# A change to a kernel

A Trainium2 kernel in raw Bass. Each change is traced through the code before it is run; then its result is given, and at the end why.

## The inputs

From the reference program:

~~~python
D_MODEL = 1024
BATCH = 1
SEQ = 256
DEPTH = 2
CHUNK = 64
Q_BLOCK = 128
ROPE_THETA = 500000.0
HEAD_DIM = 64
MLA_HEADS = 8
DIFF_HEADS = 4
FOX_HEADS = 4
D_MIX = (MLA_HEADS + DIFF_HEADS + FOX_HEADS) * HEAD_DIM
MLA_Q_RANK = 384
MLA_KV_RANK = 256
MLA_NOPE = 64
MLA_ROPE = 32
MLA_V = HEAD_DIM
DIFF_QK = HEAD_DIM // 2
DIFF_V = HEAD_DIM
DIFF_ROT = DIFF_QK // 4
DIFF_W = DIFF_HEADS * HEAD_DIM
FOX_W = FOX_HEADS * HEAD_DIM
IN_SPLITS = (MLA_Q_RANK, MLA_KV_RANK, MLA_ROPE,
             DIFF_W, DIFF_W, DIFF_W,
             FOX_W, FOX_W, FOX_W, FOX_HEADS)
IN_COLS = MLA_Q_RANK + MLA_KV_RANK + MLA_ROPE + 3 * DIFF_W + 3 * FOX_W + FOX_HEADS
N_EXPERTS = 16
N_GROUPS = 4
GROUP_SIZE = N_EXPERTS // N_GROUPS
TOP_K = 2
D_EXPERT = 512
DEEPNORM_ALPHA = (2 * DEPTH) ** 0.25
DEEPNORM_BETA = (8 * DEPTH) ** -0.25
LN_EPS = 1e-5
RMS_EPS = 1e-6
NEG_INF = -1e30
F32 = jnp.float32
DEPTH_2 = 1
QBLK = 128
EPS = 1e-6
REC_HEADS = 4
REC_DK = 128
REC_DV = 128
ATT_HEADS = 8
def setup_inputs(seed=0):
    out = dict(first_inputs(seed))
    for name, value in second_inputs(seed + 1).items():
        if name != "x":
            out[name + "_2"] = value
    return out
def setup_inputs(seed=0):
    import zlib
    import numpy as np
    out = dict(_drawn_inputs(seed))
    spreads = {}
    factors = {'mla_q_norm_g': 8.0,
     'mla_kv_norm_g': 3.451,
     'diff_lam_k1': 3.684,
     'diff_subln_g': 2.792,
     'norm1_g_2': 3.137,
     'norm2_g_2': 5.682,
     'lb_logits_2': 6.311,
     'rec_out_g_2': 8.0,
     'q_norm_g_2': 8.0,
     'k_norm_g_2': 8.0,
     'idx_k_norm_g_2': 3.944,
     'idx_k_norm_b_2': 5.08,
     'attn_out_g_2': 8.0,
     'b_rg_2': 6.687,
     'b_re_2': 8.0}
    for name, (base, spread) in spreads.items():
        noise = np.random.default_rng([zlib.crc32(name.encode()), seed]).standard_normal(out[name].shape)
        drawn = base * np.exp(spread * noise) if base else spread * noise
        out[name] = jnp.asarray(drawn.astype(out[name].dtype))
    for name, factor in factors.items():
        out[name] = (out[name] * factor).astype(out[name].dtype)
    return out
~~~

## The kernel

This version passes the check below. Parts that the changes do not touch are left out, as marked.

~~~python
from contextlib import ExitStack, contextmanager
import math
import numpy as np
import concourse.bass as bass
from concourse import mybir
F32 = mybir.dt.float32
I32 = mybir.dt.int32
U32 = mybir.dt.uint32
ALU = mybir.AluOpType
ACT = mybir.ActivationFunctionType
AX = mybir.AxisListType.X
P = 128
SEQ = 256
TILES = SEQ // P
D = 1024
DC = D // P
DEPTH = 2
# ... lines 18 to 29 left out
REC_HEADS, REC_D = 4, 128
TOPK = 64
BUCKETS = 32
# ... lines 33 to 38 stand in the diff
TAB = {}
_at = 0
# ... lines 41 to 47 stand in the diff
def tables():
    tab = np.zeros((P, TAB_N), np.float32)
    def put(name, value):
        a, n = TAB[name]
        tab[:, a:a + n] = np.asarray(value, np.float32).reshape(P, n)
# ... lines 53 to 68 left out
    size = (2 ** np.arange(LEVELS - 1))[None, :, None]
    pair = (s // (2 * size) == t // (2 * size)) & (s // size % 2 == 0) & (t // size % 2 == 1)
    put("level_mask", np.concatenate([pair, (s == t)], axis=1))
# ... lines 72 to 78 stand in the diff
    rel = np.arange(-(SEQ - 1), SEQ)
    half, exact, far = BUCKETS // 2, BUCKETS // 4, 128
    n = np.abs(rel)
# ... lines 82 to 88 left out
class Ring:
    def __init__(self, tensor, landed, unit_used, sources):
        self.tensor, self.landed, self.unit_used, self.sources = tensor, landed, unit_used, sources
        self.sent = 0
        self.used = 0
# ... lines 94 to 96 left out
    def landings(self, n):
        return 16 * sum(s is not None for s in self.sources[n % SLOTS:n + 1:SLOTS])
    def after(self, n):
        n += 1
        while n < len(self.sources) and self.sources[n] is None:
            n += 1
        return n
    def feed(self, sp, consumed):
        while self.sent < min(len(self.sources), consumed + SLOTS):
            n = self.sent
            source = self.sources[n]
            if source is not None:
                if n >= SLOTS:
                    sp.wait_ge(self.unit_used, n - SLOTS + 1)
                sp.dma_start(self.view(n, source.shape[1]), source).then_inc(self.landed[n % SLOTS], 16)
            self.sent += 1
def build(nc, a, scratch, outs, stop=None):
    ctx = ExitStack()
    with ctx:
        def sb(name, shape, dt=F32):
            return ctx.enter_context(nc.sbuf_tensor(name, shape, dt))
        ring_mem = sb("ring", [P, SLOTS, SLOT])
        tab = sb("tab", [P, TAB_N])
# ... lines 120 to 131 stand in the diff
            return tab[:, at:at + n]
        ident, upto, before, ones = (table(x) for x in ("ident", "upto", "before", "ones"))
        def region(at, *dims):
# ... lines 135 to 144 left out
        def unit(w, chunks, lo, hi):
            sources.append(w.rearrange("(c p) n -> p c n", p=P)[:, :, lo:hi])
            return len(sources) - 1
        def cut(w, chunks, cols, width):
            return [unit(w, chunks, x, min(x + width, cols)) for x in range(0, cols, width)]
        def expert_units(gate, up, down):
# ... lines 151 to 160 stand in the diff
            plan.append({
                "in": cut(a["w_in"][l], DC, IN1, 512),
                "uq": cut(a["mla_w_uq"][l], 3, 768, 768),
# ... lines 164 to 173 left out
        landed = [ctx.enter_context(nc.semaphore(f"landed{i}")) for i in range(SLOTS)]
        unit_used = ctx.enter_context(nc.semaphore("unit_used"))
        ring = Ring(ring_mem, landed, unit_used, sources)
        @contextmanager
        def stage(*names):
            with ExitStack() as s:
                sems = [s.enter_context(nc.semaphore(x)) for x in names]
                with nc.Block(no_gpsimd_drain=True) as block:
                    yield sems, block
                for x in sems:
                    nc.sync.sem_clear(x)
        class Chain:
            def __init__(self, eng, sem):
                self.eng, self.sem, self.n = eng, sem, 0
            def __call__(self, ins):
                ins.then_inc(self.sem, 1)
                self.n += 1
                self.eng.wait_ge(self.sem, self.n)
        V, S, G, T = nc.vector, nc.scalar, nc.gpsimd, nc.tensor
        def bc(x, dims, at):
            return x.unsqueeze(at).broadcast_to(tuple(dims))
        def load_stage(pairs):
            with stage("loaded") as ((loaded,), block):
                @block.scalar
                def _(act):
                    with nc.allow_non_contiguous_dma("small vectors, once"):
                        for dst, src in pairs:
                            act.dma_start(dst, src).then_inc(loaded, 16)
                    act.wait_ge(loaded, 16 * len(pairs))
        def every(x, n):
            return x.rearrange("(o n) -> o n", o=1).broadcast_to((P, n))
        def turn_stage(src, n, rows, dst):
            banks = (n + 1) // 2
            with stage("turned", "act_copied", "dve_copied") as ((turned, act_copied, dve_copied), block):
                @block.tensor
                def _(pe):
                    for b in range(banks):
                        if b >= BANKS:
                            pe.wait_ge((act_copied, dve_copied)[b % 2], (b - BANKS) // 2 + 1)
                        for i in range(2 * b, min(2 * b + 2, n)):
                            for t in range(TILES):
                                at = (i % 2) * SEQ + t * P
                                last = T.transpose(ps[0:rows, b % BANKS, at:at + P], src(t, i), ident)
                        last.then_inc(turned, 1)
                def copy(eng, b, sem, op):
                    i, m = 2 * b, min(2, n - 2 * b)
                    eng.wait_ge(turned, b + 1)
                    op(dst[0:rows, i:i + m, :], ps[0:rows, b % BANKS, 0:m * SEQ]
                       .rearrange("p (i t) -> p i t", i=m)).then_inc(sem, 1)
                @block.scalar
                def _(act):
                    for b in range(0, banks, 2):
                        copy(act, b, act_copied, lambda o, i: S.activation(o, i, ACT.Copy))
                @block.vector
                def _(dve):
# ... lines 229 to 240 stand in the diff
                        w = ring.view(u, chunks)
                        pe.wait_ge(ring.landed[u % SLOTS], ring.landings(u))
                        for t in range(TILES):
                            if i >= BANKS // 2:
                                pe.wait_ge(copied[t], i - BANKS // 2 + 1)
                            for c in range(chunks):
# ... lines 247 to 260 stand in the diff
                    copy(act, 0, lambda o, i: S.activation(o, i, ACT.Copy))
                @block.vector
                def _(dve):
                    copy(dve, 1, V.tensor_copy)
# ... lines 265 to 286 left out
                def _(act):
                    act.wait_ge(moment, 1)
                    S.activation(small[:, 30:32], small[:, 28:30], ACT.Sqrt).then_inc(rooted, 1)
# ... lines 290 to 307 left out
                def _(act):
                    for i, (x, *_) in enumerate(jobs):
                        g = x.shape[1]
                        act.wait_ge(moment, i + 1)
                        S.activation(small[:, 64:64 + g], small[:, 32:32 + g], ACT.Sqrt).then_inc(rooted, 1)
        def attend_stage(heads, dh, qT, kT, value, scale, bias, out, prob, probT, combine=None):
# ... lines 314 to 380 left out
                def _(dve):
                    program(Chain(dve, chain))
# ... lines 383 to 424 left out
        with stage("start") as ((start,), block):
            @block.sync
            def _(sp):
                sp.dma_start(h[:, :, :], a["x"][0].rearrange("(t p) n -> p t n", p=P)).then_inc(start, 16)
                ring.feed(sp, 0)
                sp.wait_ge(start, 48)
            @block.scalar
            def _(act):
                act.dma_start(tab[:, :], a["tab"]).then_inc(start, 16)
                with nc.allow_non_contiguous_dma("256 positions"):
                    act.dma_start(positions_i[:, :], a["positions"].rearrange("o (t p) -> p (o t)", p=P))\
                        .then_inc(start, 16)
# ... lines 437 to 439 left out
        with stage("sines") as ((sines,), block):
            @block.scalar
            def _(act):
                S.activation(trig[:, :, :, :], ang, ACT.Sin).then_inc(sines, 1)
        def finish_here():
            with stage("store") as ((store,), block):
                @block.sync
# ... lines 447 to 453 stand in the diff
                def _(pe):
                    for t in range(TILES):
                        for c in range(DC):
                            last = T.matmul(ps[:, t, 0:n], hT[:, c, t * P:(t + 1) * P], w[:, c, :],
                                            start=c == 0, stop=c == DC - 1)
                    last.then_inc(done, 1)
                    pe.wait_ge(done, 1)
        def top2(link, x, t_room):
            vals, hot = t_room[:, 0:8], t_room[:, 8:40].rearrange("p (j e) -> p j e", j=2)
            link(V.max(vals, x))
# ... lines 464 to 470 stand in the diff
            link(V.memset(pad[:, 4:8], -3e38))
            link(V.tensor_copy(pad[:, 0:4], x4))
# ... lines 473 to 475 left out
            link(V.tensor_scalar(room[:, 20:24], table("iota")[:, 0:4], room[:, 16:17], None, ALU.is_equal))
# ... lines 477 to 483 left out
        def route1(link):
            router_b = par_at(PAR1, "router_b")
            for t in range(TILES):
                score, biased = small[:, 16 * t:16 * t + 16], small[:, 32:48]
# ... lines 488 to 490 left out
                hi = small[:, 48:56].rearrange("p (g e) -> p g e", g=4)
                lo = small[:, 56:64].rearrange("p (g e) -> p g e", g=4)
# ... lines 493 to 496 left out
                link(V.tensor_reduce(small[:, 72:76], lo, AX, ALU.max))
                link(V.tensor_tensor(small[:, 68:72], small[:, 68:72], small[:, 72:76], ALU.max))
                link(V.tensor_tensor(small[:, 64:68], small[:, 64:68], small[:, 68:72], ALU.add))
# ... lines 500 to 607 stand in the diff
        sources_of[plan[DEPTH]["experts"]] = (a["w1_2"][0], a["w3_2"][0], a["w2_2"][0])
        def turn_h():
            turn_stage(lambda t, c: h[:, t, c * P:(c + 1) * P], DC, P, hT)
# ... lines 611 to 617 left out
        for l in range(DEPTH):
# ... lines 619 to 689 left out
                def _(act):
                    act.wait_ge(asked, 1)
                    S.activation(small[:, 194:196], small[:, 192:194], ACT.Exp).then_inc(answered, 1)
# ... lines 693 to 726 left out
                def _(act):
                    act.wait_ge(asked, 1)
                    S.activation(e, n, ACT.Exp).then_inc(answered, 1)
                    act.wait_ge(answered, 1)
                    S.activation(e, e, ACT.Ln, bias=1.0).then_inc(answered, 1)
            with stage("summed", "chain") as ((summed, chain), block):
                @block.tensor
                def _(pe):
# ... lines 735 to 737 left out
                    for i in range(FOX_HEADS):
# ... lines 739 to 742 left out
                        T.matmul(row[:, P:SEQ], f[1], upto, start=False, stop=True).then_inc(summed, 1)
# ... lines 744 to 764 left out
            rw = region(0, DC, N_EXPERTS)
            load_stage([(rw, a["router_w"].rearrange("(c p) e -> p c e", p=P))])
            router_stage(rw, N_EXPERTS)
            with stage("scores") as ((scores,), block):
                @block.scalar
                def _(act):
# ... lines 771 to 777 stand in the diff
                return
        plan2 = plan[DEPTH]
        PAR2 = {"norm_g": (0, D), "mod_a": (1024, D), "rec_g": (2048, 512), "att_g": (2560, 512), "q_g": (3072, 64),
                "k_g": (3136, 64), "idx_g": (3200, 64), "idx_b": (3264, 64), "route_b": (3328, 20),
                "room": (3400, 1720)}
        p2 = lambda name: par_at(PAR2, name)
# ... lines 784 to 787 left out
        load_stage([(p2("norm_g"), every(a["norm1_g_2"][0], D)), (p2("rec_g"), every(a["rec_out_g_2"][0], 512)),
                    (p2("att_g"), every(a["attn_out_g_2"][0], 512)), (p2("q_g"), every(a["q_norm_g_2"][0], 64)),
                    (p2("k_g"), every(a["k_norm_g_2"][0], 64)), (p2("idx_g"), every(a["idx_k_norm_g_2"][0], 64)),
                    (p2("idx_b"), every(a["idx_k_norm_b_2"][0], 64)),
                    (p2("route_b")[:, 0:4], every(a["b_rg_2"][0], 4)),
# ... lines 793 to 800 stand in the diff
            @block.sync
            def _(sp):
                ring.feed(sp, ring.after(units[-1]))
            @block.tensor
            def _(pe):
                pe.wait_ge(cond_done, 1)
                for i, u in enumerate(units):
                    w = ring.view(u, DC)
                    pe.wait_ge(landed[u % SLOTS], ring.landings(u))
                    if i >= BANKS:
                        pe.wait_ge(added, i - BANKS + 1)
# ... lines 812 to 825 stand in the diff
            rms_stage([(h[:, t, :].unsqueeze(1), out[:, t, :].unsqueeze(1), 1e-6, [gain.unsqueeze(1)])
                       for t in range(TILES)], squares)
# ... lines 828 to 832 left out
        u_rows = region(6 * D, TILES, D)
        with stage("kept") as ((kept,), block):
            @block.sync
            def _(sp):
                sp.dma_start(scratch["mod"].rearrange("(o n) -> o n", o=1), mod[0:1, 2 * D:6 * D]).then_inc(kept, 16)
                sp.wait_ge(kept, 16)
# ... lines 839 to 942 left out
            def _(act):
                S.activation(z[:, :, 1536:2048], z[:, :, 1536:2048], ACT.Silu).then_inc(gated, 1)
# ... lines 945 to 954 left out
            def _(pe):
                for i in range(HEADS):
                    T.matmul(ps[:, i, :], rel[:, i:i + 1].broadcast_to((BUCKETS, P)), buckets,
                             start=True, stop=True).then_inc(spread_rows, 1)
            @block.scalar
            def _(act):
                for i in range(HEADS):
                    act.wait_ge(spread_rows, i + 1)
                    S.activation(bias_rows[:, i, :], ps[:, i, :], ACT.Copy).then_inc(copied_rows, 1)
# ... lines 964 to 997 left out
            def _(act):
                act.wait_ge(moment, 1)
                S.activation(small[:, 22:24], small[:, 20:22], ACT.Sqrt).then_inc(rooted, 1)
# ... lines 1001 to 1004 left out
            def _(pe):
                for t in range(TILES):
                    for i in range(HEADS):
                        last = T.matmul(ps[:, 4 * t + i // 2, (i % 2) * SEQ:(i % 2 + 1) * SEQ],
                                        iqT[0:HD, i, t * P:(t + 1) * P], ikT[0:HD, 0, :], start=True, stop=True)
                    last.then_inc(scored, 1)
# ... lines 1011 to 1044 left out
        def add_gated(gate, rows):
            def program(link):
                for t in range(TILES):
# ... lines 1048 to 1061 stand in the diff
            base = 288
            @block.scalar
            def _(act):
                for t in range(TILES):
                    act.wait_ge(asked, 2 * t + 1)
                    S.activation(small[:, 24:28], small[:, 20:24], ACT.Exp).then_inc(answered, 1)
                    act.wait_ge(asked, 2 * t + 2)
                    S.activation(small[:, 29:30], small[:, 28:29], ACT.Exp).then_inc(answered, 1)
            @block.vector
            def _(dve):
                link = Chain(dve, chain)
                for t in range(TILES):
# ... lines 1074 to 1079 left out
                    vals, hot = top2(link, small[:, 112:128], small[:, 160:224])
                    V.tensor_tensor(small[:, 28:29], vals[:, 1:2], vals[:, 0:1], ALU.subtract).then_inc(asked, 1)
                    dve.wait_ge(answered, 2 * t + 2)
                    link(V.tensor_reduce(small[:, 30:31], small[:, 24:28], AX, ALU.add))
                    link(V.tensor_scalar(small[:, 31:32], small[:, 29:30], 1.0, None, ALU.add))
                    link(V.tensor_tensor(small[:, 32:33], small[:, 30:31], small[:, 31:32], ALU.mult))
# ... lines 1086 to 1094 stand in the diff
    import numpy as _np
    import concourse.bacc as _bacc
    from concourse import mybir as _mybir
# ... lines 1098 to 1103 left out
    for name, value in given.items():
        value = _np.ascontiguousarray(value)
# ... lines 1106 to 1109 left out
    scratch = {n: nc.dram_tensor(f"scratch_{n}", s, F32, kind="Internal").ap() for n, s in SCRATCH.items()}
# ... lines 1111 to 1113 left out
~~~

## The check

Each version is built for the chip and then run in the instruction-level simulator with its race detector on. The run must end, and the outputs must be finite and agree with the reference within bounds. A version can fail by a data race, a semaphore race, a deadlock, NaN or inf, wrong values, a read of memory that it has not written, or a refusal by the build. The simulator fills memory that was never written with NaN and refuses most reads of bytes that still belong to an earlier tile. The race detector takes semaphore waits and drains, with what follows from them, as order. Queue order serves between TensorE's matmuls and transposes, except in the row-tile case below; on another engine it does not order a compute instruction's write after an earlier compute instruction's read, whatever the distance. It also counts as data races, when nothing orders them, two engines on one PSUM bank and 32-partition quadrant, reads included; two matmuls from different row tiles of one tiling mode into one bank and quadrant; and two Pool instructions in which different Q7 cores both read or both write the same 16 partitions, the cores being counted from each operand's start partition. A wait on an engine's compute instruction covers its earlier compute instructions. Most reads of SBUF or PSUM bytes last written under another tensor's name are refused, padding included.

## Change 1, to the kernel above

~~~diff
--- before.py
+++ after.py
@@ -33,6 +33,9 @@
 LEVELS = 8
 N_EXPERTS, N_GROUPS, D_EXPERT = 16, 4, 512
 EC = D_EXPERT // P
+PAIRS = N_EXPERTS // 2
+PADDED = N_EXPERTS + 2
+CAP = 64
 SLOT = 4096
 SLOTS = 6
 BANKS, BANK = 8, 512
@@ -41,7 +44,7 @@
 for _name, _n in (("ident", P), ("upto", P), ("before", P), ("ones", P), ("chunk_mask", TILES * SEQ),
                   ("causal_mask", TILES * SEQ), ("spans", LEVELS * P), ("last_span", P),
                   ("level_mask", LEVELS * P), ("freq_mla", MLA_ROPE // 2), ("freq_diff", DIFF_ROT // 2),
-                  ("iota", N_EXPERTS)):
+                  ("iota", CAP)):
     TAB[_name] = (_at, _n)
     _at += _n
 TAB_N = _at
@@ -72,7 +75,7 @@
     f = lambda n: np.float32(THETA) ** (-np.arange(0, n, 2, dtype=np.float32) / np.float32(n))
     put("freq_mla", np.broadcast_to(f(MLA_ROPE), (P, MLA_ROPE // 2)))
     put("freq_diff", np.broadcast_to(f(DIFF_ROT), (P, DIFF_ROT // 2)))
-    put("iota", np.broadcast_to(np.arange(N_EXPERTS), (P, N_EXPERTS)))
+    put("iota", np.broadcast_to(np.arange(CAP), (P, CAP)))
     return tab
 SCRATCH = {"mod": (4 * D,), "bias_rows": (HEADS * P * 2 * SEQ + 2 * SEQ,)}
 def bucket_table():
@@ -120,12 +123,13 @@
         h = sb("h", [P, TILES, D])
         hT = sb("hT", [P, DC, SEQ])
         par = sb("par", [P, 5120])
-        ARENA = 15000
+        ARENA = 14900
         arena = sb("arena", [P, ARENA])
         trig = sb("trig", [P, TILES, 2, 20])
         positions_i = sb("positions_i", [P, TILES], I32)
         small = sb("small", [P, 512])
         index = sb("index", [P, 16], U32)
+        crowded = sb("crowded", [P, 1], I32)
         ps = ctx.enter_context(nc.psum_tensor("ps", [P, BANKS, BANK], F32))
         def table(name):
             at, n = TAB[name]
@@ -151,10 +155,10 @@
             while len(sources) % SLOTS:
                 sources.append(None)
             first = len(sources)
-            for e in range(N_EXPERTS):
-                unit(gate[e], DC, 0, D_EXPERT)
-                unit(up[e], DC, 0, D_EXPERT)
-                unit(down[e], EC, 0, D)
+            for pair in range(PAIRS):
+                for w in (gate, up, down):
+                    for e in (2 * pair, 2 * pair + 1):
+                        unit(w[e], DC if w is not down else EC, 0, w.shape[2])
             return first
         plan = []
         for l in range(DEPTH):
@@ -229,12 +233,20 @@
                     for b in range(1, banks, 2):
                         copy(dve, b, dve_copied, V.tensor_copy)
         def project_stage(xT, chunks, jobs):
-            last_job = {u: i for i, (u, *_) in enumerate(jobs)}
             with stage("group_done", "act_copied", "dve_copied") as ((group_done, act_copied, dve_copied), block):
                 copied = (act_copied, dve_copied)
+                signals, n = {}, 0
+                for i, (u, *_) in enumerate(jobs):
+                    for t in range(TILES):
+                        if t == TILES - 1 and (i + 1 == len(jobs) or jobs[i + 1][0] != u):
+                            signals[i, t] = (ring.unit_used, ring.after(u), ring.after(u) - ring.used)
+                            ring.used = ring.after(u)
+                        else:
+                            n += 1
+                            signals[i, t] = (group_done, n, 1)
                 @block.sync
                 def _(sp):
-                    ring.feed(sp, ring.after(jobs[-1][0]))
+                    ring.feed(sp, ring.used)
                 @block.tensor
                 def _(pe):
                     for i, (u, lo, width, _) in enumerate(jobs):
@@ -247,14 +259,12 @@
                                 last = T.matmul(ps[:, (TILES * i + t) % BANKS, 0:width],
                                                 xT[:, c, t * P:(t + 1) * P], w[:, c, lo:lo + width],
                                                 start=c == 0, stop=c == chunks - 1)
-                            last.then_inc(group_done, 1)
-                        if last_job[u] == i:
-                            pe.wait_ge(group_done, TILES * (i + 1))
-                            pe.sem_inc(ring.unit_used, ring.after(u) - ring.used)
-                            ring.used = ring.after(u)
+                            sem, _, by = signals[i, t]
+                            last.then_inc(sem, by)
                 def copy(eng, t, op):
                     for i, (_, _, width, dst) in enumerate(jobs):
-                        eng.wait_ge(group_done, TILES * i + t + 1)
+                        sem, value, _ = signals[i, t]
+                        eng.wait_ge(sem, value)
                         op(dst(t), ps[:, (TILES * i + t) % BANKS, 0:width]).then_inc(copied[t], 1)
                 @block.scalar
                 def _(act):
@@ -447,7 +457,8 @@
                 def _(sp):
                     sp.dma_start(outs[0].rearrange("(t p) n -> p t n", p=P), h[:, :, :]).then_inc(store, 16)
                     sp.wait_ge(store, 16)
-        gates = small[:, 448:448 + TILES * N_EXPERTS].rearrange("p (t e) -> p t e", t=TILES)
+        gates = small[:, 400:400 + TILES * PADDED].rearrange("p (t e) -> p t e", t=TILES)
+        place = small[:, 440:440 + TILES * PADDED].rearrange("p (t e) -> p t e", t=TILES)
         def router_stage(w, n):
             with stage("done") as ((done,), block):
                 @block.tensor
@@ -464,7 +475,7 @@
             link(V.max_index(index[:, 0:8], vals, x))
             link(V.tensor_copy(t_room[:, 40:48], index[:, 0:8]))
             for j in range(2):
-                link(V.tensor_scalar(hot[:, j, :], table("iota"), t_room[:, 40 + j:41 + j], None, ALU.is_equal))
+                link(V.tensor_scalar(hot[:, j, :], table("iota")[:, 0:N_EXPERTS], t_room[:, 40 + j:41 + j], None, ALU.is_equal))
             return vals, hot
         def first_of_groups(link, x4, room):
             pad, vals = room[:, 0:8], room[:, 8:16]
@@ -500,108 +511,233 @@
                 group, _ = first_of_groups(link, small[:, 64:68], small[:, 80:112])
                 keep_group(link, small[:, 112:128], biased, group, small[:, 128:160])
                 _, hot = top2(link, small[:, 112:128], small[:, 160:224])
-                g = gates[:, t, :]
-                link(V.tensor_tensor(small[:, 224:240], hot[:, 0, :], hot[:, 1, :], ALU.add))
-                link(V.tensor_tensor(small[:, 240:256], small[:, 224:240], score, ALU.mult))
+                g = gates[:, t, 0:N_EXPERTS]
+                link(V.tensor_tensor(place[:, t, 0:N_EXPERTS], hot[:, 0, :], hot[:, 1, :], ALU.add))
+                link(V.tensor_tensor(small[:, 240:256], place[:, t, 0:N_EXPERTS], score, ALU.mult))
                 link(V.tensor_reduce(small[:, 256:257], small[:, 240:256], AX, ALU.add))
                 link(V.reciprocal(small[:, 257:258], small[:, 256:257]))
                 link(V.tensor_scalar(g, small[:, 240:256], small[:, 257:258], None, ALU.mult))
-        def experts_stage(first):
+        def place_stage():
+            with stage("counted", "chain") as ((counted, chain), block):
+                chosen = [place[:, t, 0:N_EXPERTS] for t in range(TILES)]
+                @block.tensor
+                def _(pe):
+                    pe.wait_ge(chain, 2)
+                    T.matmul(ps[:, 0, 0:16], before, chosen[0], start=True, stop=True)
+                    T.matmul(ps[:, 1, 0:16], ones, chosen[0], start=True, stop=False)
+                    T.matmul(ps[:, 1, 0:16], before, chosen[1], start=False, stop=True)
+                    T.matmul(ps[:, 2, 0:16], ones, chosen[0], start=True, stop=False)
+                    T.matmul(ps[:, 2, 0:16], ones, chosen[1], start=False, stop=True).then_inc(counted, 1)
+                @block.vector
+                def _(dve):
+                    link = Chain(dve, chain)
+                    link(V.memset(place[:, :, N_EXPERTS:], 0.0))
+                    link(V.memset(gates[:, :, N_EXPERTS:], 0.0))
+                    dve.wait_ge(counted, 1)
+                    for t in range(TILES):
+                        link(V.scalar_tensor_tensor(chosen[t], ps[:, t, 0:16], 1.0, chosen[t], ALU.add, ALU.mult))
+                    link(V.tensor_scalar(place[:, :, :], place[:, :, :], -1.0, None, ALU.add))
+                    link(V.tensor_reduce(small[:, 0:1], ps[:, 2, 0:16], AX, ALU.max))
+                    link(V.tensor_scalar(crowded[:, :], small[:, 0:1], float(CAP), None, ALU.is_gt))
+        def experts_stage(first, tokens):
             y = arena[:, 0:TILES * D].rearrange("p (t n) -> p t n", t=TILES)
             at = TILES * D
-            sig, act_rows = region(at, 2, 512), region(at + 1024, 2, 512)
-            actT = region(at + 2048, 2, EC, P)
-            names = ("gu_done", "sig_done", "rows_done", "turned", "copied", "down_done", "cleared")
-            base = first
-            with stage(*names) as ((gu_done, sig_done, rows_done, turned, copied, down_done, cleared), block):
-                pairs = N_EXPERTS // 2
-                here = [ring.landings(first + j) for j in range(SLOTS)]
-                assert ring.used == first
-                ring.used = first + 3 * N_EXPERTS
+            sig, rows = region(at, 512), region(at + 512, 512)
+            actT = region(at + 1024, EC, P)
+            picked = region(at + 1536, DC, P)
+            sel = region(at + 2560, TILES, 2, CAP)
+            sel_gate = region(at + 2816, TILES, 2, CAP)
+            selT = region(at + 3072, TILES * P)
+            out_rows = region(at + 3328, D)
+            zeros = region(at + 4352, P + 512)
+            flat = lambda x: x.rearrange("p e s -> p (e s)")
+            W = [ring_mem[:, j, :].rearrange("p (c w) -> p c w", c=DC if j < 4 else EC) for j in range(SLOTS)]
+            here = [ring.landings(first + j) for j in range(SLOTS)]
+            assert ring.used == first
+            ring.used = first + 3 * N_EXPERTS
+            mats = sources_of[first]
+            names = ("cleared", "sel_done", "sel_gate_done", "gathered", "picked_lo", "picked_hi", "sig_done",
+                     "rows_done", "turned", "actT_done", "selT_done", "down_lo", "out_lo", "out_hi", "scattered",
+                     "gu_done", "d_sig", "d_rows", "d_turned", "d_actT", "d_down", "y_copied")
+            with stage(*names) as (sems, block):
+                (cleared, sel_done, sel_gate_done, gathered, picked_lo, picked_hi, sig_done, rows_done, turned,
+                 actT_done, selT_done, down_lo, out_lo, out_hi, scattered,
+                 gu_done, d_sig, d_rows, d_turned, d_actT, d_down, y_copied) = sems
+                def is_crowded(eng):
+                    return eng.value_load(crowded[0:1, 0:1], min_val=0, max_val=1) > 0
                 @block.sync
                 def _(sp):
                     ring.feed(sp, first)
                     assert ring.sent == first + SLOTS
-                    with sp.Fori(1, pairs) as i:
+                    with sp.Fori(1, PAIRS) as i:
                         for j in range(SLOTS):
-                            mat = (sources_of[first][j % 3])
-                            e = j // 3
-                            sp.wait_ge(unit_used, i * SLOTS + (first - SLOTS + j + 1))
-                            w = mat[bass.ds(2 * i + e, 1)].rearrange("o (c p) n -> p (o c) n", p=P)
-                            c = w.shape[1]
-                            dst = ring_mem[:, j, :].rearrange("p (c w) -> p c w", c=c)
-                            sp.dma_start(dst, w).then_inc(landed[j], 16)
+                            w = mats[j // 2][bass.ds(2 * i + j % 2, 1)].rearrange("o (c p) n -> p (o c) n", p=P)
+                            sp.wait_ge(unit_used, i * SLOTS + (first - SLOTS + 2 * (j // 2) + 2))
+                            sp.dma_start(W[j], w).then_inc(landed[j], 16)
                     ring.sent = first + 3 * N_EXPERTS
                     ring.feed(sp, first + 3 * N_EXPERTS)
                 @block.tensor
                 def _(pe):
                     pe.wait_ge(cleared, 1)
                     for b in range(4):
-                        T.matmul(ps[:, b, :], sig[:, 0, 0:P], sig[:, 0, :], start=True, stop=True)
-                    with pe.Fori(0, pairs) as i:
-                        for e in range(2):
+                        T.matmul(ps[:, b, :], zeros[:, 0:P], zeros[:, P:], start=True, stop=True)
+                    def gather(half):
+                        for c in range(4 * half, 4 * half + 4):
                             for t in range(TILES):
-                                n = 2 * e + t
-                                for m in range(2):
-                                    slot = 3 * e + m
-                                    w = ring_mem[:, slot, :].rearrange("p (c w) -> p c w", c=DC)
+                                last = T.matmul(ps[:, 4 + half, (c % 4) * P:(c % 4 + 1) * P],
+                                                tokens[:, t, c * P:(c + 1) * P], flat(sel[:, t]),
+                                                start=t == 0, stop=t == TILES - 1)
+                        return last
+                    with pe.If(is_crowded(pe)):
+                        with pe.Fori(0, PAIRS) as i:
+                            for e in range(2):
+                                for t in range(TILES):
+                                    n = 2 * e + t
+                                    for m in range(2):
+                                        if t == 0:
+                                            pe.wait_ge(landed[2 * m + e], i * 16 + here[2 * m + e])
+                                        if m == 0:
+                                            pe.wait_ge(d_rows, i * 4 + n)
+                                        for c in range(DC):
+                                            last = T.matmul(ps[:, 4 + m, :], hT[:, c, t * P:(t + 1) * P],
+                                                            W[2 * m + e][:, c, :], start=c == 0, stop=c == DC - 1)
+                                        last.then_inc(gu_done, 1)
+                                    pe.wait_ge(d_rows, i * 4 + (n + 1))
+                                    for k in range(EC):
+                                        last = T.transpose(ps[:, 6, k * P:(k + 1) * P],
+                                                           rows[:, k * P:(k + 1) * P], ident)
+                                    last.then_inc(d_turned, 1)
                                     if t == 0:
-                                        pe.wait_ge(landed[slot], i * 16 + here[slot])
-                                    if m == 0 and n >= 1:
-                                        pe.wait_ge(rows_done, i * 4 + n)
-                                    elif m == 0:
-                                        pe.wait_ge(rows_done, i * 4)
-                                    for c in range(DC):
-                                        last = T.matmul(ps[:, 4 + m, :], hT[:, c, t * P:(t + 1) * P], w[:, c, :],
+                                        pe.wait_ge(landed[4 + e], i * 16 + here[4 + e])
+                                    pe.wait_ge(d_actT, i * 4 + (n + 1))
+                                    for k in range(EC):
+                                        for x in range(2):
+                                            last = T.matmul(ps[:, 2 * t + x, :], actT[:, k, :],
+                                                            W[4 + e][:, k, x * 512:(x + 1) * 512],
+                                                            start=False, stop=True, skip_group_check=True)
+                                    last.then_inc(d_down, 1)
+                            pe.wait_ge(d_down, i * 4 + 4)
+                            pe.sem_inc(unit_used, SLOTS)
+                    with pe.Else():
+                        pe.wait_ge(sel_done, 1)
+                        gather(0).then_inc(gathered, 1)
+                        gather(1).then_inc(gathered, 1)
+                        with pe.Fori(0, PAIRS) as i:
+                            pe.wait_ge(picked_lo, i + 1)
+                            pe.wait_ge(picked_hi, i + 1)
+                            for m in range(2):
+                                for e in range(2):
+                                    pe.wait_ge(landed[2 * m + e], i * 16 + here[2 * m + e])
+                                for c in range(DC):
+                                    for e in range(2):
+                                        last = T.matmul(ps[CAP * e:CAP * e + CAP, 6 + m, :],
+                                                        picked[:, c, CAP * e:CAP * e + CAP], W[2 * m + e][:, c, :],
                                                         start=c == 0, stop=c == DC - 1)
-                                    if m == 0 or t == 0:
-                                        last.then_inc(gu_done, 1)
-                                    else:
-                                        last.then_inc(gu_done, 1)
-                                pe.wait_ge(rows_done, i * 4 + (n + 1))
+                                last.then_inc(unit_used, 2)
+                            pe.wait_ge(sel_done, i + 2)
+                            gather(0).then_inc(gathered, 1)
+                            pe.wait_ge(rows_done, i + 1)
+                            for k in range(EC):
+                                T.transpose(ps[:, 6, k * P:(k + 1) * P], rows[:, k * P:(k + 1) * P], ident)
+                            pe.wait_ge(sel_gate_done, i + 1)
+                            for t in range(TILES):
+                                last = T.transpose(ps[:, 7, t * P:(t + 1) * P], flat(sel_gate[:, t]), ident)
+                            last.then_inc(turned, 1)
+                            gather(1).then_inc(gathered, 1)
+                            pe.wait_ge(actT_done, i + 1)
+                            pe.wait_ge(selT_done, i + 1)
+                            for e in range(2):
+                                pe.wait_ge(landed[4 + e], i * 16 + here[4 + e])
+                            for x in range(2):
                                 for k in range(EC):
-                                    last = T.transpose(ps[:, 6, k * P:(k + 1) * P],
-                                                       act_rows[:, 0, k * P:(k + 1) * P], ident)
-                                last.then_inc(turned, 1)
-                                slot = 3 * e + 2
-                                w = ring_mem[:, slot, :].rearrange("p (c w) -> p c w", c=EC)
-                                if t == 0:
-                                    pe.wait_ge(landed[slot], i * 16 + here[slot])
-                                pe.wait_ge(copied, i * 4 + (n + 1))
-                                for k in range(EC):
-                                    for x in range(2):
-                                        last = T.matmul(ps[:, 2 * t + x, :], actT[:, 0, k, :],
-                                                        w[:, k, x * 512:(x + 1) * 512],
-                                                        start=False, stop=True, skip_group_check=True)
-                                last.then_inc(down_done, 1)
-                            pe.wait_ge(down_done, i * 4 + (2 * e + 2))
-                            pe.sem_inc(unit_used, 3)
+                                    for e in range(2):
+                                        last = T.matmul(ps[CAP * e:CAP * e + CAP, 6 + x, :],
+                                                        actT[:, k, CAP * e:CAP * e + CAP],
+                                                        W[4 + e][:, k, x * 512:(x + 1) * 512],
+                                                        start=k == 0, stop=k == EC - 1)
+                                if x == 0:
+                                    last.then_inc(down_lo, 1)
+                                else:
+                                    last.then_inc(unit_used, 2)
+                            for x, sem in ((0, out_lo), (1, out_hi)):
+                                pe.wait_ge(sem, i + 1)
+                                for t in range(TILES):
+                                    last = T.matmul(ps[:, 2 * t + x, :], selT[:, t * P:(t + 1) * P],
+                                                    out_rows[:, x * 512:(x + 1) * 512],
+                                                    start=False, stop=True, skip_group_check=True)
+                            last.then_inc(scattered, 1)
                 @block.scalar
                 def _(act):
-                    with act.Fori(0, pairs) as i:
-                        for n in range(4):
-                            act.wait_ge(gu_done, i * 8 + (2 * n + 1))
-                            if n:
-                                act.wait_ge(rows_done, i * 4 + n)
-                            S.activation(sig[:, 0, :], ps[:, 4, :], ACT.Silu).then_inc(sig_done, 1)
-                            act.wait_ge(turned, i * 4 + (n + 1))
-                            act.wait_ge(down_done, i * 4 + n)
-                            S.activation(actT[:, 0, :, :].rearrange("p k t -> p (k t)"), ps[:, 6, :], ACT.Copy)\
-                                .then_inc(copied, 1)
+                    with act.If(is_crowded(act)):
+                        with act.Fori(0, PAIRS) as i:
+                            for n in range(4):
+                                act.wait_ge(gu_done, i * 8 + (2 * n + 1))
+                                act.wait_ge(d_rows, i * 4 + n)
+                                S.activation(sig, ps[:, 4, :], ACT.Silu).then_inc(d_sig, 1)
+                                act.wait_ge(d_turned, i * 4 + (n + 1))
+                                act.wait_ge(d_down, i * 4 + n)
+                                S.activation(actT.rearrange("p k t -> p (k t)"), ps[:, 6, :], ACT.Copy)\
+                                    .then_inc(d_actT, 1)
+                    with act.Else():
+                        lo = picked[:, 0:4, :].rearrange("p c s -> p (c s)")
+                        act.wait_ge(gathered, 1)
+                        S.activation(lo, ps[:, 4, :], ACT.Copy).then_inc(picked_lo, 1)
+                        with act.Fori(0, PAIRS) as i:
+                            act.wait_ge(unit_used, i * SLOTS + (first + 2))
+                            act.wait_ge(rows_done, i)
+                            S.activation(sig, ps[:, 6, :], ACT.Silu).then_inc(sig_done, 1)
+                            act.wait_ge(gathered, i * 2 + 3)
+                            S.activation(lo, ps[:, 4, :], ACT.Copy).then_inc(picked_lo, 1)
+                            act.wait_ge(turned, i + 1)
+                            act.wait_ge(unit_used, i * SLOTS + first)
+                            S.activation(actT.rearrange("p k t -> p (k t)"), ps[:, 6, :], ACT.Copy)\
+                                .then_inc(actT_done, 1)
+                            act.wait_ge(down_lo, i + 1)
+                            act.wait_ge(scattered, i)
+                            S.activation(out_rows[:, 0:512], ps[:, 6, :], ACT.Copy).then_inc(out_lo, 1)
                 @block.vector
                 def _(dve):
-                    V.memset(sig[:, 0, :], 0.0).then_inc(cleared, 1)
-                    with dve.Fori(0, pairs) as i:
-                        for n in range(4):
-                            e, t = n // 2, n % 2
-                            dve.wait_ge(gu_done, i * 8 + (2 * n + 2))
-                            dve.wait_ge(sig_done, i * 4 + (n + 1))
-                            dve.wait_ge(turned, i * 4 + n)
-                            V.scalar_tensor_tensor(act_rows[:, 0, :], sig[:, 0, :],
-                                                   gates[:, t, bass.ds(2 * i + e, 1)], ps[:, 5, :],
-                                                   ALU.mult, ALU.mult).then_inc(rows_done, 1)
-                    dve.wait_ge(down_done, 2 * N_EXPERTS)
-                    V.tensor_copy(y, ps[:, 0:4, :].rearrange("p (t x) n -> p t (x n)", t=TILES)).then_inc(cleared, 1)
+                    V.memset(zeros, 0.0).then_inc(cleared, 1)
+                    def one_hots(pair):
+                        return V.tensor_tensor(sel, bc(bc(table("iota"), (P, 2, CAP), 1), (P, TILES, 2, CAP), 1),
+                                               bc(place[:, :, bass.ds(2 * pair, 2)], (P, TILES, 2, CAP), 3),
+                                               ALU.is_equal)
+                    def gated(pair):
+                        return V.tensor_tensor(sel_gate, sel, bc(gates[:, :, bass.ds(2 * pair, 2)],
+                                                                 (P, TILES, 2, CAP), 3), ALU.mult)
+                    with dve.If(is_crowded(dve)):
+                        with dve.Fori(0, PAIRS) as i:
+                            for n in range(4):
+                                e, t = n // 2, n % 2
+                                dve.wait_ge(gu_done, i * 8 + (2 * n + 2))
+                                dve.wait_ge(d_sig, i * 4 + (n + 1))
+                                dve.wait_ge(d_turned, i * 4 + n)
+                                V.scalar_tensor_tensor(rows, sig, gates[:, t, bass.ds(2 * i + e, 1)], ps[:, 5, :],
+                                                       ALU.mult, ALU.mult).then_inc(d_rows, 1)
+                        dve.wait_ge(d_down, 2 * N_EXPERTS)
+                    with dve.Else():
+                        hi = picked[:, 4:8, :].rearrange("p c s -> p (c s)")
+                        one_hots(0).then_inc(sel_done, 1)
+                        dve.wait_ge(sel_done, 1)
+                        gated(0).then_inc(sel_gate_done, 1)
+                        dve.wait_ge(gathered, 2)
+                        V.tensor_copy(hi, ps[:, 5, :]).then_inc(picked_hi, 1)
+                        with dve.Fori(0, PAIRS) as i:
+                            dve.wait_ge(sel_gate_done, i + 1)
+                            one_hots(i + 1).then_inc(sel_done, 1)
+                            dve.wait_ge(unit_used, i * SLOTS + (first + 4))
+                            dve.wait_ge(sig_done, i + 1)
+                            V.tensor_tensor(rows, sig, ps[:, 7, :], ALU.mult).then_inc(rows_done, 1)
+                            dve.wait_ge(turned, i + 1)
+                            V.tensor_copy(selT, ps[:, 7, 0:SEQ]).then_inc(selT_done, 1)
+                            dve.wait_ge(sel_done, i + 2)
+                            gated(i + 1).then_inc(sel_gate_done, 1)
+                            dve.wait_ge(gathered, i * 2 + 4)
+                            V.tensor_copy(hi, ps[:, 5, :]).then_inc(picked_hi, 1)
+                            dve.wait_ge(unit_used, i * SLOTS + (first + 6))
+                            V.tensor_copy(out_rows[:, 512:], ps[:, 7, :]).then_inc(out_hi, 1)
+                        dve.wait_ge(scattered, PAIRS)
+                    V.tensor_copy(y, ps[:, 0:4, :].rearrange("p (t x) n -> p t (x n)", t=TILES)).then_inc(y_copied, 1)
             return y
         sources_of = {plan[l]["experts"]: (a["exp_w_gate"][l], a["exp_w_up"][l], a["exp_w_down"][l])
                       for l in range(DEPTH)}
@@ -771,7 +907,8 @@
                     S.activation(small[:, 0:32].rearrange("p (t e) -> p t e", t=TILES), ps[:, 0:2, 0:16],
                                  ACT.Sigmoid).then_inc(scores, 1)
             vector_stage(route1)
-            y = experts_stage(plan[l]["experts"])
+            place_stage()
+            y = experts_stage(plan[l]["experts"], h)
             layer_norm_stage(1e-5, p1("ln2_g"), p1("ln2_b"), y)
             if stop == f"ln2_{l}":
                 finish_here()
@@ -793,8 +930,10 @@
                     (p2("route_b")[:, 4:20], every(a["b_re_2"][0], 16)),
                     (cond, a["c_2"].rearrange("o (c p) -> p (o c)", p=P)),
                     (mod, every(a["b_ada_2"][0], 6 * D))])
-        with stage("cond_done", "group_done", "added") as ((cond_done, group_done, added), block):
+        with stage("cond_done", "added") as ((cond_done, added), block):
             units = plan2["ada"]
+            assert ring.used == units[0] and ring.after(units[-1]) == units[-1] + 1
+            ring.used = units[-1] + 1
             @block.scalar
             def _(act):
                 S.activation(small[:, 8:16], cond, ACT.Silu).then_inc(cond_done, 1)
@@ -812,14 +951,11 @@
                     for c in range(DC):
                         last = T.matmul(ps[:, i % BANKS, :], small[:, 8 + c:9 + c].broadcast_to((P, P)), w[:, c, :],
                                         start=c == 0, stop=c == DC - 1)
-                    last.then_inc(group_done, 1)
-                    pe.wait_ge(group_done, i + 1)
-                    pe.sem_inc(unit_used, ring.after(u) - ring.used)
-                    ring.used = ring.after(u)
+                    last.then_inc(unit_used, 1)
             @block.vector
             def _(dve):
-                for i in range(len(units)):
-                    dve.wait_ge(group_done, i + 1)
+                for i, u in enumerate(units):
+                    dve.wait_ge(unit_used, u + 1)
                     part = mod[:, 512 * i:512 * i + 512]
                     V.tensor_tensor(part, part, ps[:, i % BANKS, :], ALU.add).then_inc(added, 1)
         def modulated_stage(gain, scale, shift, out, squares):
@@ -1048,14 +1184,15 @@
                     link(V.tensor_tensor(rows[:, t, :], rows[:, t, :], gate, ALU.mult))
                     link(V.tensor_tensor(h[:, t, :], h[:, t, :], rows[:, t, :], ALU.add))
             vector_stage(program)
-        rw = region(8 * D, DC, 20)
+        rw = region(10 * D, DC, 20)
+        moe_rows = region(8 * D, TILES, D)
         load_stage([(room[:, 0:D], kept_mod(0)), (p2("norm_g"), every(a["norm2_g_2"][0], D)),
                     (p2("mod_a"), kept_mod(1)), (par[:, 2048:3072], kept_mod(2)),
                     (rw[:, :, 0:4], a["w_rg_2"][0].rearrange("(c p) e -> p c e", p=P)),
                     (rw[:, :, 4:20], a["w_re_2"][0].rearrange("(c p) e -> p c e", p=P))])
         add_gated(room[:, 0:D], mix)
-        modulated_stage(p2("norm_g"), par[:, 2048:3072], p2("mod_a"), u_rows, region(4 * D, TILES * D))
-        turn_stage(lambda t, c: u_rows[:, t, c * P:(c + 1) * P], DC, P, hT)
+        modulated_stage(p2("norm_g"), par[:, 2048:3072], p2("mod_a"), moe_rows, region(4 * D, TILES * D))
+        turn_stage(lambda t, c: moe_rows[:, t, c * P:(c + 1) * P], DC, P, hT)
         router_stage(rw, 20)
         load_stage([(room[:, 0:D], kept_mod(3))])
         with stage("chain", "asked", "answered") as ((chain, asked, answered), block):
@@ -1086,9 +1223,11 @@
                     link(V.reciprocal(small[:, 33:34], small[:, 32:33]))
                     link(V.tensor_tensor(small[:, 34:35], small[:, 33:34], small[:, 29:30], ALU.mult))
                     link(V.tensor_scalar(small[:, 36:52], hot[:, 0, :], small[:, 33:34], None, ALU.mult))
-                    link(V.scalar_tensor_tensor(gates[:, t, :], hot[:, 1, :], small[:, 34:35], small[:, 36:52],
+                    link(V.tensor_tensor(place[:, t, 0:N_EXPERTS], hot[:, 0, :], hot[:, 1, :], ALU.add))
+                    link(V.scalar_tensor_tensor(gates[:, t, 0:N_EXPERTS], hot[:, 1, :], small[:, 34:35], small[:, 36:52],
                                                 ALU.mult, ALU.add))
-        y = experts_stage(plan2["experts"])
+        place_stage()
+        y = experts_stage(plan2["experts"], moe_rows)
         add_gated(room[:, 0:D], y)
         finish_here()
 def kernel(**inputs):
~~~

### Trace

1. Hunks in order.
- Constants: PAIRS=8, PADDED=18, CAP=64; the `iota` table goes 16→64 columns.
- ARENA 15000→14900; new `crowded` [P,1] I32.
- `expert_units`: order per pair is gate, gate, up, up, down, down.
- `project_stage`: the last matmul of a unit increments `unit_used` itself; the other groups use `group_done`.
- `gates` at small 400..436, `place` at 440..476; `top2` slices iota to 16.
- `route1` writes `place`; new `place_stage` (banks 0–2, `counted`, `chain`).
- `experts_stage`: zero-fill, then `If(is_crowded)` dense, else gathered; 22 semaphores, banks 0–7.
- Ada stage: `unit_used` replaces `group_done`.
- Second half: `moe_rows` at 8D, `rw` at 10D, `place` written after routing.

2. SBUF total, in words: ring 24576, tab 3748 (before the change), h 2048, hT 2048, par 5120, arena 15000, trig 80, positions 2, small 512, index 16: 53150 words = 212600 bytes against about 212992. The change is −400+192+4 bytes, so 212396. It fits. Whether a left-out region reaches past word 14900 is not shown.

3. `project_stage`. Is slot reuse still ordered? For a unit's last job and t=1 the increment is `ring.after(u) - ring.used` on that matmul. A wait on it covers the earlier matmuls, so SP's `wait_ge(unit_used, n - SLOTS + 1)` orders the refill after every read of the unit. The copies wait for `group_done` n, or `unit_used` equal to `ring.after(u)`; every matmul group has exactly one entry in `signals`, and increments come from one queue in program order. `ring.used` is final before `feed`. This needs the jobs of one unit to be adjacent; the job lists are left out.
Is an increment above 1 legal on a matmul? The Trainium skill's overview gives compute semaphores an increment of 1 as a rule, while the old `pe.sem_inc(unit_used, ...)` was a sequencer form. `then_inc(sem, by)` takes a count, yet no printed line of the version before the change shows a compute instruction with a count other than 1. This stays as a residual risk.

4. Ada stage. Each unit adds 1 and DVE waits `u + 1`; the assert requires that `ring.used` equals units[0] and that no padding follows. After the experts `ring.used = first + 48`, the next source index if ada is cut first. PE still waits for `added` before reusing a bank. Consistent.

5. `place_stage`. Is `place` written first? `route1` writes columns 0:16 for both t, the memsets the pads. PE waits for `chain` 2, then banks 0, 1 and 2 hold prefix counts and totals; the groups are in separate banks, the first with `start=True`. DVE waits for `counted`, covering all five matmuls, before overwriting `chosen`. (count+1)*chosen−1 gives rank or −1, if `before` is strict precedence (its fill is left out). Pads become −1, gate pads 0. `scalar_tensor_tensor` has one PSUM input. `crowded` is written at the end and its link waited on, so the value loads in the next stage come after it.

6. Weights. Sources run gate 2i, gate 2i+1, up, up, down, down, matching slots 0–5, `W[j]` (8×512 for j<4, 4×1024 after) and `mats[j // 2]`. SP at i=1, j=0 waits for first+2, j=2 first+4, j=4 first+6; at i=7, j=0 first+38. PE reaches these after both gates, both ups and both downs. A refill of slot j thus follows its readers, and `landed[j]` has one DMA in flight. After the loop the feed for n=first+48 wants first+43, met at first+44, when both gates are done.

7. Prologue of the sparse branch. `sel` [P,2,2,64] is `iota` compared against `place[:, :, ds(0,2)]`: three free dimensions, all at partition 0. PE waits for `sel_done` 1 and gathers into bank 4 (`gathered` 1) and bank 5 (2). Each column group runs t=0 start, t=1 add, and is complete before the next start clears the bank's bits. ACT copies bank 4, DVE bank 5.

8. Loop, i=0. PE waits for `picked_lo`, `picked_hi` 1 and `landed`, then writes bank 6 rows 0–63 and 64–127. Does the second start clear the first group's bits? The Trainium skill's PSUM page says clearing goes by bank and written quadrants; 0–63 and 64–127 are distinct quadrants, and the operands have K=128, so there are column tiles only, no row tiles. Closed.
`unit_used` first+2 releases Silu of bank 6; first+4 with `sig_done` 1 releases `rows` from bank 7. PE transposes into bank 6 only after `rows_done` 1, which follows the Silu, and into bank 7 after the same DVE read. `turned` 1 releases ACT's `actT` and DVE's `selT`; the down matmuls wait for both before rewriting banks 6 and 7. `down_lo` releases the lo copy while bank 7 is written. Scatter waits for `out_lo`, `out_hi`.

9. Write-after-read across pairs, i=3. `one_hots(4)` overwrites `sel`: `sel_gate_done` 4 covers DVE's read, and the previous trip's `gathered` 8 covers both PE gathers of pair 3. `gated(4)` comes after `turned` 4. `picked` lo is overwritten after `gathered` 9, hi after 10; both are PE instructions after the gate and up reads. `rows` follows `turned` 3. `sig` waits for `rows_done` 3. `actT` waits for first+18. `out_rows` lo waits for `scattered` 3; hi waits for first+24, an increment behind pair 2's scatter on PE. `selT` follows `turned` 4, also behind that scatter. Next gate writes to bank 6 follow `out_lo`, up writes to bank 7 `out_hi`; gathers into banks 4 and 5 follow `picked_lo` and `picked_hi`. No gap.

10. Last trip, i=7: `one_hots(8)` reads columns 16:18, inside PADDED; place −1 gives zeros, and the gathered extra pair is finite zeros. Empty slots give Silu(0)·0 = 0. DVE waits for `scattered` 8 before reading banks 0–3, whose bits the zero matmuls set, so the `start=False` adds accumulate.
Cycle? PE's first gather needs only `sel_done` i+2, issued at DVE's loop top; ACT needs that gather before `turned`; DVE needs `turned` before `gathered` 2i+4, and PE issues them in that order. No cycle.

11. Dense branch, should counts exceed 64. n=0..3: bank 4/5 rewrite waits for `d_rows`, `rows` waits for `d_turned` n, `actT` for `d_down` n, bank 6 for the earlier `d_actT`. `gu_done` gains 8 a pair, `d_down` 4, ending at 32, which DVE awaits. `unit_used` gains 6 after `d_down` 4i+4, which meets SP's largest wait. Either branch leaves first+48.

12. Arena: the expert scratch ends at 2048+4992=7040, below `moe_rows` at 8192..10240 and `rw` 10240..10400. The old `u_rows` at 6144..8192 would have been hit by `out_rows`, which explains the move. Where `mix` lies is left out, so its distance from `rw` at 10D is not checked. `tokens` = h matches hT in the first layers; `moe_rows` matches the later hT.

13. Weighing. No fault follows from the printed lines. The riskiest new access is the refill of `sel` under PE's gathers, closed by `dve.wait_ge(gathered, i * 2 + 4)`. What remains is the matmul increment by 2, the engine-level value loads and branches, and unseen arena and `small` uses. The forecast is a pass.

Verdict before the run: it passes the check (chance of passing: 76 in 100).

### Result

The version passed the check.

## Why change 1 passed

A near version was refused by the build:

~~~text
AssertionError: ran out of SBUF while allocating tensor crowded (dt.int32[128, 1]); need 4B, have 0B (base=229344, top=229344)
  line 1249, in kernel: build(nc, aps, scratch, [out])
  line 132, in build: crowded = sb("crowded", [P, 1], I32)
  line 120, in sb: return ctx.enter_context(nc.sbuf_tensor(name, shape, dt))
~~~

From that version to this one (the hunks that bear on the fault; 2 others are left out):

~~~diff
--- before.py
+++ after.py
@@ -124,5 +124,5 @@
         hT = sb("hT", [P, DC, SEQ])
         par = sb("par", [P, 5120])
-        ARENA = 15000
+        ARENA = 14900
         arena = sb("arena", [P, ARENA])
         trig = sb("trig", [P, TILES, 2, 20])
@@ -586,5 +586,5 @@
                             for t in range(TILES):
                                 last = T.matmul(ps[:, 4 + half, (c % 4) * P:(c % 4 + 1) * P],
-                                                h[:, t, c * P:(c + 1) * P], flat(sel[:, t]),
+                                                tokens[:, t, c * P:(c + 1) * P], flat(sel[:, t]),
                                                 start=t == 0, stop=t == TILES - 1)
                         return last
@@ -1185,5 +1185,6 @@
                     link(V.tensor_tensor(h[:, t, :], h[:, t, :], rows[:, t, :], ALU.add))
             vector_stage(program)
-        rw = region(8 * D, DC, 20)
+        rw = region(10 * D, DC, 20)
+        moe_rows = region(8 * D, TILES, D)
         load_stage([(room[:, 0:D], kept_mod(0)), (p2("norm_g"), every(a["norm2_g_2"][0], D)),
                     (p2("mod_a"), kept_mod(1)), (par[:, 2048:3072], kept_mod(2)),
@@ -1191,6 +1192,6 @@
                     (rw[:, :, 4:20], a["w_re_2"][0].rearrange("(c p) e -> p c e", p=P))])
         add_gated(room[:, 0:D], mix)
-        modulated_stage(p2("norm_g"), par[:, 2048:3072], p2("mod_a"), u_rows, region(4 * D, TILES * D))
-        turn_stage(lambda t, c: u_rows[:, t, c * P:(c + 1) * P], DC, P, hT)
+        modulated_stage(p2("norm_g"), par[:, 2048:3072], p2("mod_a"), moe_rows, region(4 * D, TILES * D))
+        turn_stage(lambda t, c: moe_rows[:, t, c * P:(c + 1) * P], DC, P, hT)
         router_stage(rw, 20)
         load_stage([(room[:, 0:D], kept_mod(3))])
@@ -1227,5 +1228,5 @@
                                                 ALU.mult, ALU.add))
         place_stage()
-        y = experts_stage(plan2["experts"])
+        y = experts_stage(plan2["experts"], moe_rows)
         add_gated(room[:, 0:D], y)
         finish_here()
~~~

The tightest place is SBUF space, held by `ARENA = 14900`. The printed tensors before `crowded`, with `iota` at 64 columns, come to 53198 words with the old arena: 212792 bytes. At that point the near version's message reports `need 4B, have 0B`. The deciding rule is the builder's allocator, as the message states it. Cutting the arena frees 400 bytes, so `crowded` fits.

The refusal hid a second difference, not run: the near version gathers from `h[:, t, ...]` in every layer, while the last layer's `hT` is turned from modulated rows. Wrong values are likely there on the gathered branch. The passing version passes `moe_rows` and keeps it at 8192 to 10240, above the expert scratch, which ends at 7040. The old `u_rows`, 6144 to 8192, would overlap `out_rows` (5376 to 6400) and `zeros` (6400 to 7040).

Among the synchronisation risks, `sel` is rewritten under PE's gathers. On trip 3, `one_hots(4)` follows the previous trip's `dve.wait_ge(gathered, i * 2 + 4)`, value 8, which covers both gathers of pair 3.

On a chip. No chip run of this version is shown, and a pass in the simulator leaves that open.

The trace in hindsight. The forecast was right. Step 9 decides the ordering; its values recount correctly. Step 2 is false on the limit, "against about 212992": the message shows 0 bytes left at 212792 for the printed tensors. Its sum of 212396 is right and still fits. The pass settles for the check the doubts of steps 3, 12 and 13: `last.then_inc(sem, by)` on a matmul, engine value loads and branches, and unseen uses of the arena and `small`. Steps 2, 3, 5 and 12 rested partly on left-out lines. Which branch of `is_crowded` ran is not printed, so step 11 may be untested. The trace named no fault.

To carry over. When a change adds tensors to a nearly full SBUF, sum every allocation and check it against the builder's actual room, even for a 4-byte tensor. When experts gather rows instead of using a transposed copy, check that the gathered rows are the ones that copy was made from and that the new scratch spares them.
